# A change to a kernel

A Trainium2 kernel in raw Bass. Each change is traced through the code before it is run; then its result is given, and at the end why.

## The inputs

From the reference program:

~~~python
D_MODEL = 1024
BATCH = 1
SEQ = 512
DEPTH = 1
DEC_BATCH = 1
DEC_SEQ = 256
PAST_LEN = 128
SSM_EXPAND = 2
D_INNER = SSM_EXPAND * D_MODEL
SSM_HEAD_DIM = 64
SSM_HEADS = D_INNER // SSM_HEAD_DIM
SSM_GROUPS = 8
HEADS_PER_GROUP = SSM_HEADS // SSM_GROUPS
D_STATE = 128
CONV_K = 5
CHUNK = 128
CONV_CH = D_INNER + 2 * SSM_GROUPS * D_STATE
DT_MIN = 1e-3
DT_MAX = 1e-1
POOL_WIDTH = D_MODEL
POOL_WINDOWS = (2, 4, 8, 16)
POOL_GROUPS = len(POOL_WINDOWS)
POOL_GROUP_DIM = POOL_WIDTH // POOL_GROUPS
N_EXPERTS = 16
CAPACITY_FACTOR = 2
EXPERT_FF = 2816
EPS = 1e-6
IN_COLS = D_INNER + CONV_CH + 2 * SSM_HEADS + POOL_WIDTH + 2 * D_MODEL
kernel_name = "hybrid_ssd_pool_ec_encoder"
~~~

The reference program's inputs, by name, type and shape:

~~~text
x_prompt: float32 [1, 512, 1024]
x_sample: float32 [1, 256, 1024]
norm_mix_w: float32 [1, 1024]
w_in: float32 [1, 1024, 9280]
conv_w: float32 [1, 5, 4096]
conv_b: float32 [1, 4096]
dt_bias_f: float32 [1, 32]
dt_bias_b: float32 [1, 32]
a_log_f: float32 [1, 32]
a_log_b: float32 [1, 32]
d_skip: float32 [1, 32]
ssm_norm_w: float32 [1, 2048]
w_ssm_out: float32 [1, 2048, 1024]
w_pool: float32 [1, 4, 256, 256]
pool_scale: float32 [1, 1024]
w_o: float32 [1, 1024, 1024]
norm_ffn_w: float32 [1, 1024]
w_router: float32 [1, 1024, 16]
w_gate: float32 [1, 16, 1024, 2816]
w_up: float32 [1, 16, 1024, 2816]
w_down: float32 [1, 16, 2816, 1024]
norm_final_w: float32 [1024]
~~~

## The kernel

This version passes the check below. Parts that the changes do not touch are left out, as marked.

~~~python
from contextlib import ExitStack
import concourse.bass as bass
from concourse import mybir
F32 = mybir.dt.float32
F32R = mybir.dt.float32r
I32 = mybir.dt.int32
ALU = mybir.AluOpType
ACT = mybir.ActivationFunctionType
AX_X = mybir.AxisListType.X
P = 128
D = 1024
KD = D // P
SEQS = (512, 256)
T = sum(SEQS)
NT = T // P
NTP = SEQS[0] // P
G = 8
H = 4
HD = 64
GW = H * HD
NH = 2 * G * H
# ... lines 22 to 27 stand in the diff
POOL_IN = PB + SEQS[0] + 2 * PB + SEQS[1] + PB
E = 16
CAPS = tuple(2 * s // E for s in SEQS)
SLOTS = sum(CAPS)
FT = 2816 // P
UNITS = (2,) * 5 + (1,) + (2,) * 5 + (1,)
NU = len(UNITS)
RAW = 3
# ... lines 36 to 43 stand in the diff
BWD_STATE = {2: 0, 1: 1, 0: 2, 4: 3}
def chunk_col(c):
    return c * P + (4 if c >= NTP else 0)
def heads(ap):
    return ap.rearrange("p (h w) -> p h w", h=H)
def per_head(ap):
    return ap.unsqueeze(2).to_broadcast([P, H, HD])
class Steps:
    def __init__(self, eng, sem, base=0):
        self.eng, self.sem, self.base, self.n = eng, sem, base, 0
    def __call__(self, ins):
        ins.then_inc(self.sem, 1)
        self.n += 1
        self.eng.wait_ge(self.sem, self.base + self.n)
class Alloc:
    def __init__(self, nc, ctx):
        self.nc, self.ctx = nc, ctx
    def sb(self, name, shape, dt=F32):
        return self.ctx.enter_context(self.nc.sbuf_tensor(name, shape, dt))
    def ps(self, name, shape):
        return self.ctx.enter_context(self.nc.psum_tensor(name, shape, F32))
    def sem(self, name):
        return self.ctx.enter_context(self.nc.semaphore(name))
    def sems(self, *names):
        return [self.sem(n) for n in names]
def prepare(nc, A, cst, hT, head_tab, acs):
    with ExitStack() as ctx:
        a = Alloc(nc, ctx)
        ident, tri_f, tri_b, ones, neg_half = cst
# ... lines 73 to 80 left out
        bias = a.sb("bias", [P, NH])
        alog = a.sb("alog", [P, NH])
        ea = a.sb("ea", [P, NH])
        v, r, e, z, q, p, dt, dA, acum, tot, tmp = (a.sb(f"h_{n}", [P, NT, NH])
# ... lines 85 to 93 left out
        m_x, m_xT, m_small, m_const, m_acs = a.sems("m_x", "m_xT", "m_small", "m_const", "m_acs")
        s_ssq, s_rstd, s_diag, s_bc, s_hT = a.sems("s_ssq", "s_rstd", "s_diag", "s_bc", "s_hT")
        s_dt, s_dve, s_act, s_cum, s_cumT, s_copy = a.sems("s_dt", "s_dve", "s_act", "s_cum", "s_cumT", "s_copy")
        s_neg, s_absv, s_ones, s_dA, s_de = a.sems("s_neg", "s_absv", "s_ones", "s_dA", "s_de")
        def cum(t):
            return t[:, 0:NT * NH].rearrange("p (c n) -> p c n", c=NT)
        def by_group(t):
            return t.rearrange("p c (g x) -> p g c x", g=G)
# ... lines 102 to 124 left out
        def _(act):
# ... lines 126 to 146 left out
            act.activation(q[:], tot[:], ACT.Exp).then_inc(s_act, 1)
        @block.tensor
        def _(pe):
# ... lines 150 to 153 left out
            mm.then_inc(s_bc, 1)
            pe.wait_ge(s_hT, KD)
            pe.wait_ge(m_small, 16)
            for c in range(NT):
                for k in range(KD):
                    mm = pe.matmul(cum(p_dt)[:, c, :], hT[:, k, c * P:(c + 1) * P], wdt[:, k, :],
                                   start=(k == 0), stop=(k == KD - 1))
            mm.then_inc(s_dt, 1)
            pe.wait_ge(s_dA, 3)
            for c in range(NT):
                for t, w in ((p_f, tri_f), (p_b, tri_b), (p_tot, ones)):
                    mm = pe.matmul(cum(t)[:, c, :], w[:], dA[:, c, :], start=True, stop=True)
            mm.then_inc(s_cum, 1)
            for d, (t, w) in enumerate(((p_bc, tri_f), (p_T, tri_b))):
                for c in range(NT):
                    mm = pe.matmul(t[0:G * H, c * P:(c + 1) * P], dAd[:, d, c, :], w[:],
                                   start=True, stop=True)
                mm.then_inc(s_cumT, 1)
        @block.vector
        def _(dve):
            dve.wait_ge(m_const, 96)
            dve.wait_ge(s_rstd, 2)
            for c in range(NT):
                ins = dve.tensor_scalar(diag[:, c, :], ident[:], rstd[:, c:c + 1], None, ALU.mult)
            ins.then_inc(s_diag, 1)
            dve.wait_ge(m_xT, 16)
            dve.wait_ge(s_bc, 1)
            for k in range(KD):
                dve.scalar_tensor_tensor(out=hT[:, k, :], in0=xT[:, k, :], scalar=nmix[:, k:k + 1],
                                         in1=p_bc[:, 0:T], op0=ALU.mult, op1=ALU.mult).then_inc(s_hT, 1)
# ... lines 184 to 206 left out
            dve.tensor_copy(head_tab[:, :, DT], by_group(dt[:]))
            dve.wait_ge(s_cum, 1)
            dve.tensor_copy(by_dir(acum[:], 0), by_dir(cum(p_f), 0))
# ... lines 210 to 216 stand in the diff
            dve.wait_ge(s_act, 5)
            dve.tensor_copy(head_tab[:, :, DS], by_group(z[:]))
            dve.tensor_copy(head_tab[:, :, DC], by_group(q[:]))
def mixer(nc, A, cst, hT, head_tab, acs, ys):
    with ExitStack() as ctx:
# ... lines 222 to 234 stand in the diff
        xtok = a.sb("xtok", [P, NT, GW])
        btok = a.sb("btok", [P, NT, P])
        cbm = a.sb("cbm", [P, NT, 2, P])
        xdt = a.sb("xdt", [P, NT, 2, GW])
# ... lines 239 to 246 stand in the diff
        sqj = a.sb("sqj", [P, GW])
        ssq = a.sb("ssqg", [P, NT])
        rstd = a.sb("rstdg", [P, NT])
        yt = a.sb("yt", [P, 2, T])
        pp = [a.ps(f"pp{i}", [P, 1024]) for i in range(2)]
# ... lines 252 to 269 stand in the diff
            return isinstance(g, int) and g == 0
        block = ctx.enter_context(nc.Block())
# ... lines 272 to 278 stand in the diff
            with sp.Fori(1, G) as g:
                for j in range(4):
                    sp.wait_ge(s_proj, 6 * g + (j - 5))
                    sp.dma_start(wx[:, j], A["w_x"][g, j]).then_inc(s_wx[j], 16)
                sp.wait_ge(s_proj, 6 * g)
                sp.dma_start(wz[:], A["w_z"][g]).then_inc(s_wz, 16)
# ... lines 285 to 298 stand in the diff
                pool.sem_inc(s_go, 1)
                for lo, hi in ((0, NTP), (NTP, NT)):
                    col = chunk_col(lo)
                    ins = pool.tensor_copy(ct[:, lo:hi, :].rearrange("p c n -> p (c n)"),
                                           u[:, 3, col:col + (hi - lo) * P])
                ins.then_inc(s_ct, 1)
# ... lines 305 to 320 stand in the diff
                rs = Steps(pool, s_rs, 2 * gs)
                rs(pool.tensor_scalar(ssq[:], ssq[:], 1.0 / GW, EPS, ALU.mult, ALU.add))
                rs(pool.tensor_tensor(rstd[:], ssq[:], neg_half[:], ALU.pow))
            pool.memset(pad[:], 0.0).then_inc(s_zero, 1)
            ssd(0)
            with pool.Fori(1, G) as gs:
                ssd(gs)
        @block.scalar
# ... lines 329 to 338 stand in the diff
                    act.wait_ge(s_u, 4 * g + (j - 1))
                act.activation(th[:, j % 2, :], u[:, j, :], ACT.Tanh).then_inc(s_tanh, 1)
            def tanh_z(g, j):
# ... lines 342 to 361 stand in the diff
                    act.wait_ge(s_rs, 2 * gs)
# ... lines 363 to 472 stand in the diff
                    pe.matmul(poff[:, 0, :], ct[:, c, :], st[:, FWD_STATE[c], 0, :], start=True, stop=True)
                if c in BWD_STATE:
                    pe.matmul(poff[:, 1, :], ct[:, c, :], st[:, BWD_STATE[c], 1, :], start=True, stop=True)
# ... lines 476 to 520 stand in the diff
                if j == 0 and not is0(g):
                    dve.wait_ge(s_tr, 6 * g)
                    dve.wait_ge(s_ct, g)
# ... lines 524 to 533 stand in the diff
                        tap(ins)
                ins.then_inc(s_conv, 1)
            def silu(g, j):
                dve.wait_ge(s_tanh, 4 * g + (j + 1))
                dve.wait_ge(s_conv, 4 * g + (j + 1))
                dve.scalar_tensor_tensor(out=u[:, j, :], in0=th[:, j % 2, :], scalar=1.0, in1=u[:, j, :],
                                         op0=ALU.add, op1=ALU.mult).then_inc(s_u, 1)
            def gate(g, j):
                lo, hi = (0, NTP) if j == 4 else (NTP, NT)
                dve.wait_ge(s_zt, 2 * g + (j - 3))
                flat = zs[:, lo:hi, :].rearrange("p c w -> p (c w)")
                dve.scalar_tensor_tensor(out=flat, in0=flat, scalar=1.0, in1=pp[j % 2][:, 0:(hi - lo) * GW],
                                         op0=ALU.add, op1=ALU.mult).then_inc(s_zs, 1)
            def conv_params(g):
                if not is0(g):
                    dve.wait_ge(s_conv, 4 * g)
                dve.tensor_scalar(conv_par[:].unsqueeze(1), conv_tab[:, bass.ds(g, 1), :], 0.5, None, ALU.mult)\
                   .then_inc(s_cpar, 1)
                dve.wait_ge(s_cpar, g + 1)
# ... lines 553 to 601 stand in the diff
                dve.wait_ge(s_xdt, 6 * gs + (c + 1))
                dirs = [d for d, have in enumerate((FWD_STATE, BWD_STATE)) if c in have]
                for d in dirs:
                    ins = dve.tensor_tensor(heads(off[:, d, :]), heads(poff[:, d, :]),
# ... lines 606 to 612 stand in the diff
                dve.wait_ge(s_yc, 6 * gs + (c + 1))
                dve.wait_ge(s_zs, 2 * gs + 2)
                dve.scalar_tensor_tensor(out=y[:, c, :], in0=y[:, c, :], scalar=0.5, in1=zs[:, c, :],
                                         op0=ALU.mult, op1=ALU.mult).then_inc(s_yz, 1)
            def normed(gs):
                dve.wait_ge(s_rs, 2 * gs + 2)
                dve.wait_ge(s_yz, 6 * gs + NT)
                for c in range(NT):
# ... lines 621 to 670 stand in the diff
            for j in range(4):
                conv(0, j)
                silu(0, j)
            gate(0, 4)
            gate(0, 5)
            both(1, 0)
# ... lines 677 to 679 left out
def merge(nc, A, hT, ys, mT):
    with ExitStack() as ctx:
        a = Alloc(nc, ctx)
        yT = a.sb("yT", [P, G, 2, T])
        wg = a.sb("wg", [P, 6, KD, P])
# ... lines 685 to 690 stand in the diff
        pooled = a.sb("pooled", [P, 2, T])
        ya = a.sb("ya", [P, 2, T])
        ta = a.sb("ta", [P, 2, T])
# ... lines 694 to 700 stand in the diff
        s_mm, s_ev, s_zero, s_win, s_pool, s_half, s_out, s_mg = a.sems(
            "q_mm", "q_ev", "q_zero", "q_win", "q_pool", "q_half", "q_out", "q_mg")
        U, YA, GA, MX, GB = range(5)
        steps = sum(len(WINDOWS[:q + 1]) for q in range(NQ))
        block = ctx.enter_context(nc.Block())
# ... lines 706 to 711 stand in the diff
                        order = (U, GA, GB)[j // 2]
                        sp.wait_ge(s_mm, 10 * (q - 1) + 2 * order + j % 2 + 1)
                    sp.dma_start(wg[:, j], A["w_g"][q, j]).then_inc(s_wg[j], 16)
                    if j == 1:
# ... lines 716 to 719 left out
                        if q == 0:
                            sp.dma_start(yT[:], ys.rearrange("g p i t -> p g i t")).then_inc(m_y, 16)
# ... lines 722 to 726 left out
                        sp.dma_start(icnt[:], A["icnt"][q].partition_broadcast(P)).then_inc(m_ic, 16)
        @block.tensor
        def _(pe):
            n = 0
            def product(lhs, rhs, count):
# ... lines 732 to 734 left out
                for n0, n1 in ((0, SEQS[0]), (SEQS[0], T)):
                    for k in range(count):
                        mm = pe.matmul(pq[n % 4][:, n0:n1], lhs(k), rhs(k)[:, n0:n1],
                                       start=(k == 0), stop=(k == count - 1))
                mm.then_inc(s_mm, 1)
                n += 1
            for q in range(NQ):
# ... lines 742 to 748 stand in the diff
                for i in range(2):
                    pe.wait_ge(s_wg[2 + i], 16 * (q + 1))
                    product(lambda k: wg[:, 2 + i, k, :], lambda k: hT[:, k, :], KD)
# ... lines 752 to 759 left out
        def _(act):
# ... lines 761 to 763 left out
            for q in range(NQ):
                for kind in range(5):
# ... lines 766 to 769 left out
                    for i in range(2):
                        act.wait_ge(s_mm, n + 1)
                        src = pq[n % 4]
                        if kind == U:
                            act.activation(up[:, i, PB:PB + SEQS[0]], src[:, 0:SEQS[0]], ACT.Copy)
                            ins = act.activation(up[:, i, 3 * PB + SEQS[0]:3 * PB + T], src[:, SEQS[0]:T], ACT.Copy)
                        elif kind == YA:
                            ins = act.activation(ya[:, i, :], src[:, 0:T], ACT.Copy)
                        elif kind == MX:
                            ins = act.activation(mx[:, i, :], src[:, 0:T], ACT.Copy,
                                                 scale=pscale[:, 2 * q + i:2 * q + i + 1])
                        else:
                            dst = ta if kind == GA else tb
                            ins = act.activation(dst[:, i, :], src[:, 0:T], ACT.Tanh, scale=0.5)
                        ins.then_inc(s_ev, 1)
                        n += 1
        @block.gpsimd
        def _(pool):
            pool.memset(up[:], 0.0).then_inc(s_zero, 1)
            done = 0
            for q in range(NQ):
# ... lines 791 to 794 left out
                for s in range(q + 1):
# ... lines 796 to 800 left out
                    pool.tensor_tensor(dst[:, :, 0:length], src[:, :, 0:length], src[:, :, shift:shift + length],
                                       ALU.add).then_inc(s_win, 1)
                    done += 1
                    src = dst
        @block.vector
# ... lines 806 to 811 stand in the diff
                dve.wait_ge(s_win, done)
                dve.wait_ge(s_ev, 10 * q + 2)
                dve.wait_ge(m_ic, 16 * (q + 1))
# ... lines 815 to 818 left out
                for lo, hi, border in parts:
                    n = hi - lo
                    ins = dve.tensor_tensor(pooled[:, :, lo:hi], src[:, :, lo + border - half:lo + border - half + n],
                                            icnt[:, lo:hi].unsqueeze(1).to_broadcast([P, 2, n]), ALU.mult)
                ins.then_inc(s_out, 1)
                chained += 1
                dve.wait_ge(s_out, chained)
                for lo, hi, border in parts:
                    ins = dve.tensor_tensor(pooled[:, :, lo:hi], pooled[:, :, lo:hi],
                                            up[:, :, lo + border:hi + border], ALU.subtract)
                ins.then_inc(s_pool, 1)
                dve.wait_ge(s_ev, 10 * q + 2 * GA + 2)
                ins = dve.scalar_tensor_tensor(out=ya[:], in0=ta[:], scalar=1.0, in1=ya[:], op0=ALU.add, op1=ALU.mult)
                ins.then_inc(s_out, 1)
                dve.wait_ge(s_ev, 10 * q + 2 * GB + 2)
                ins = dve.scalar_tensor_tensor(out=mx[:], in0=tb[:], scalar=1.0, in1=mx[:], op0=ALU.add, op1=ALU.mult)
                ins.then_inc(s_out, 1)
                chained += 2
                dve.wait_ge(s_out, chained)
                dve.scalar_tensor_tensor(out=mT[:, 2 * q:2 * q + 2, :], in0=ya[:], scalar=0.5, in1=mx[:],
                                         op0=ALU.mult, op1=ALU.add).then_inc(s_mg, 1)
def router(nc, A, cst, mT, h2, xa, idx, aff):
    with ExitStack() as ctx:
        a = Alloc(nc, ctx)
        ident, tri_f, tri_b, ones, neg_half = cst
# ... lines 844 to 856 left out
        ROWS = 32 + E
# ... lines 858 to 873 left out
        m_c, s_st, r_wo = a.sems("m_c", "r_st", "r_wo")
# ... lines 875 to 1054 left out
        ident = cst[0]
# ... lines 1056 to 1086 left out
        turned = p_x[:].rearrange("p (k s) -> p k s", k=KD)[:, :, 0:SLOTS]
# ... lines 1088 to 1223 left out
            def turn(e, u):
                n = NU * e + u
                pe.wait_ge(s_hid, n + 3)
                pe.wait_ge(s_hl, n + 1)
                for i in range(UNITS[u]):
                    mm = pe.transpose(p_h[u % 2][:, i * SLOTS:(i + 1) * SLOTS], hid[:, u % 2, i * P:(i + 1) * P],
                                      ident[0:SLOTS, 0:SLOTS])
                mm.then_inc(s_t, 1)
# ... lines 1232 to 1314 left out
    ys = nc.dram_tensor("ys", (G, P, 2, T), F32).ap()
# ... lines 1316 to 1319 left out
        cst = [a.sb(n, [P, P]) for n in ("ident", "tri_f", "tri_b", "ones")] + [a.sb("neg_half", [P, NT])]
# ... lines 1321 to 1324 left out
            hT = m.sb("hT", [P, KD, T])
            with ExitStack() as front:
                head_tab = Alloc(nc, front).sb("head_tab", [P, G, 5, NT, 2 * H])
# ... lines 1328 to 1334 left out
def kernel(**inputs):
# ... lines 1336 to 1359 left out
    nw = w["ssm_norm_w"][0].reshape(G, 2, P).transpose(2, 0, 1)
    skip = np.broadcast_to(w["d_skip"][0].reshape(1, G, H), (P, G, H))
    gate = w["w_gate"][0].reshape(E, KD, P, FT, P)
# ... lines 1363 to 1381 left out
    arrays = {
        "x": x.reshape(NT, P, D),
        "xT": x.T.reshape(KD, P, T).transpose(1, 0, 2),
        "norm_mix": w["norm_mix_w"][0].reshape(KD, P).T,
        "w_dt": dtw.transpose(0, 1, 3, 2, 4).reshape(P, KD, NH),
        "dt_bias": by_head(w["dt_bias_f"][0], w["dt_bias_b"][0]),
        "a_log": by_head(w["a_log_f"][0], w["a_log_b"][0]),
# ... lines 1389 to 1395 stand in the diff
        "pool_scale": w["pool_scale"][0].reshape(KD, P).T,
        "w_o": w["w_o"][0].reshape(KD, P, D).transpose(1, 0, 2),
        "norm_ffn": w["norm_ffn_w"][0],
        "w_router": w["w_router"][0].reshape(KD, P, E).transpose(1, 0, 2),
# ... lines 1400 to 1410 left out
    A = {k[3:]: nc.dram_tensor(k, v.shape, _mybir.dt.from_np(v.dtype), kind="ExternalInput").ap()
         for k, v in arrays.items()}
# ... lines 1413 to 1416 left out
~~~

## The check

Each version is built for the chip and then run in the instruction-level simulator with its race detector on. The run must end, and the outputs must be finite and agree with the reference within bounds. A version can fail by a data race, a semaphore race, a deadlock, NaN or inf, wrong values, a read of memory that it has not written, or a refusal by the build. The simulator fills memory that was never written with NaN and refuses most reads of bytes that still belong to an earlier tile.

## Change 1, to the kernel above

~~~diff
--- before.py
+++ after.py
@@ -22,6 +22,7 @@
 TAPS = 5
 CONV_IN = 2 + SEQS[0] + 4 + SEQS[1] + 2
 CONV_OUT = CONV_IN - (TAPS - 1)
+PARTS = 4 * 3 + NT
 NQ = 4
 WINDOWS = (2, 4, 8, 16)
 PB = 8
@@ -36,8 +37,9 @@
 UT = max(UNITS)
 UW = UT * P * (2 * KD + KD)
 EPS = 1e-6
-ACUM, DT, DTDE, DS, DC = range(5)
+NACUM, DT, DTDE, DS, DC = range(5)
 LOG_TERMS = 9
+DEC = 3
 STATE_STEPS = ((0, 3), (1, 2), (2, 1), (4, 5))
 STATE_FROM = (None, 0, 1, None)
 FWD_STATE = {1: 0, 2: 1, 3: 2, 5: 3}
@@ -210,7 +212,7 @@
             dve.tensor_copy(by_dir(acum[:], 1), by_dir(cum(p_b), 1))
             chain(dve.tensor_copy(tot[:], cum(p_tot)))
             dve.tensor_tensor(v[:], tot[:], acum[:], ALU.subtract).then_inc(s_de, 1)
-            dve.tensor_copy(head_tab[:, :, ACUM], by_group(acum[:]))
+            dve.tensor_scalar(head_tab[:, :, NACUM], by_group(acum[:]), -1.0, None, ALU.mult)
             dve.wait_ge(s_act, 3)
             chain(dve.tensor_tensor(p[:], v[:], dt[:], ALU.mult))
             dve.tensor_copy(head_tab[:, :, DTDE], by_group(p[:]))
@@ -222,13 +224,13 @@
         a = Alloc(nc, ctx)
         ident, tri_f, tri_b, ones, neg_half = cst
         conv_tab = a.sb("conv_tab", [P, G, 4 * (TAPS + 1)])
-        out_tab = a.sb("out_tab", [P, G, 2 + H])
+        skip_tab = a.sb("skip_tab", [P, G, H])
         conv_par = a.sb("conv_par", [P, 4 * (TAPS + 1)])
-        out_par = a.sb("out_par", [P, 2 + H])
+        skip = a.sb("skip", [P, H])
         head_par = a.sb("head_par", [P, 5, NT, 2 * H])
         wx = a.sb("wx", [P, 4, KD, P])
         wz = a.sb("wz", [P, KD, GW])
-        pad = a.sb("pad", [P, 4, CONV_IN])
+        pad = a.sb("pad", [P, 2, CONV_IN])
         u = a.sb("u", [P, 4, CONV_OUT])
         th = a.sb("th", [P, 2, CONV_OUT])
         ct = a.sb("ct", [P, NT, P])
@@ -239,8 +241,7 @@
         xw = a.sb("xw", [P, NT, 2, GW])
         st = a.sb("st", [P, len(STATE_STEPS), 2, GW])
         stt = a.sb("stt", [P, 2, GW])
-        bc = a.sb("bc", [P, 2, 2, H, P])
-        dec = a.sb("dec", [P, 2, 2, H, P])
+        dec = a.sb("dec", [P, DEC, 2, H, P])
         zs = a.sb("zs", [P, NT, GW])
         y = a.sb("y", [P, NT, GW])
         off = a.sb("off", [P, 2, GW])
@@ -252,18 +253,18 @@
         ptr = a.ps("ptr", [P, 3, P])
         pst = a.ps("pst", [P, 2, GW])
         poff = a.ps("poff", [P, 2, GW])
-        pdy = a.ps("pdy", [P, 2 * GW])
-        pdg, pyt = pdy[:, 0:GW], pdy[:, GW:2 * GW]
-        pcb = pdy[:, 0:P]
+        pdg = a.ps("pdg", [P, GW])
+        pyt = pst[:, 0, :]
+        pcb = (pdg[:, 0:P], poff[:, 0, 0:P])
         m_par, s_wz, s_ysp = a.sems("m_par", "s_wz", "s_ysp")
         s_wx = a.sems(*[f"s_wx{j}" for j in range(4)])
-        s_bc = a.sems("s_bc0", "s_bc1")
+        s_bc = a.sems(*[f"s_bc{i}" for i in range(DEC)])
         s_zero, s_go, s_hpar, s_cpar = a.sems("s_zero", "s_go", "s_hpar", "s_cpar")
         s_proj, s_pad, s_tap, s_conv, s_tanh, s_u = a.sems("s_proj", "s_pad", "s_tap", "s_conv", "s_tanh", "s_u")
         s_zt, s_zs = a.sems("s_zt", "s_zs")
         s_tr, s_xb, s_cbm, s_ct, s_xdt = a.sems("s_tr", "s_xb", "s_cbm", "s_ct", "s_xdt")
         s_ust, s_stm, s_st = a.sems("s_ust", "s_stm", "s_st")
-        s_seg, s_exp, s_m, s_y = a.sems("s_seg", "s_exp", "s_m", "s_y")
+        s_exp, s_m, s_y = a.sems("s_exp", "s_m", "s_y")
         s_ycs, s_yc, s_yz = a.sems("s_ycs", "s_yc", "s_yz")
         s_sq, s_rs, s_yn, s_yt, s_yte = a.sems("s_sq", "s_rs", "s_yn", "s_yt", "s_yte")
         def is0(g):
@@ -272,7 +273,7 @@
         @block.sync
         def _(sp):
             sp.dma_start(conv_tab[:], A["conv_tab"]).then_inc(m_par, 16)
-            sp.dma_start(out_tab[:], A["out_tab"]).then_inc(m_par, 16)
+            sp.dma_start(skip_tab[:], A["d_skip"]).then_inc(m_par, 16)
             for j in range(4):
                 sp.dma_start(wx[:, j], A["w_x"][0, j]).then_inc(s_wx[j], 16)
             sp.dma_start(wz[:], A["w_z"][0]).then_inc(s_wz, 16)
@@ -285,14 +286,14 @@
         @block.gpsimd
         def _(pool):
             def load_bc(gs, c):
-                if not (is0(gs) and c < 2):
-                    pool.wait_ge(s_seg, 6 * gs + (c - 1))
-                pool.dma_start(bc[:, c % 2].rearrange("p d h l -> p (d h) l"),
+                if not (is0(gs) and c < DEC):
+                    pool.wait_ge(s_y, 6 * gs + (c - DEC + 1))
+                pool.dma_start(dec[:, c % DEC].rearrange("p d h l -> p (d h) l"),
                                acs[bass.ds(gs * 2 * H, 2 * H), c * P:(c + 1) * P].partition_broadcast(P))\
-                    .then_inc(s_bc[c % 2], 16)
+                    .then_inc(s_bc[c % DEC], 16)
             def ssd(gs):
-                load_bc(gs, 0)
-                load_bc(gs, 1)
+                for c in range(DEC):
+                    load_bc(gs, c)
                 pool.wait_ge(s_u, 4 * gs + 4)
                 if not is0(gs):
                     pool.wait_ge(s_y, 6 * gs)
@@ -305,16 +306,17 @@
                 pool.wait_ge(s_hpar, gs + 1)
                 if not is0(gs):
                     pool.wait_ge(s_ust, 4 * gs)
-                    pool.wait_ge(s_yt, 6 * gs)
                 for c in range(NT):
                     pool.wait_ge(s_xb, 6 * gs + (c + 1))
                     for d in range(2):
                         for dst, kind in ((xdt, DT), (xw, DTDE)):
                             pool.tensor_tensor(heads(dst[:, c, d, :]), heads(xtok[:, c, :]),
                                                per_head(head_par[:, kind, c, d * H:(d + 1) * H]), ALU.mult)
-                    pool.tensor_tensor(heads(y[:, c, :]), heads(xtok[:, c, :]), per_head(out_par[:, 2:2 + H]),
+                    if not is0(gs):
+                        pool.wait_ge(s_yt, 6 * gs + (c - 5))
+                    pool.tensor_tensor(heads(y[:, c, :]), heads(xtok[:, c, :]), per_head(skip[:]),
                                        ALU.mult).then_inc(s_xdt, 1)
-                for c in range(2, NT):
+                for c in range(DEC, NT):
                     load_bc(gs, c)
                 pool.wait_ge(s_sq, 6 * gs + NT)
                 pool.sem_inc(s_go, 1)
@@ -329,10 +331,11 @@
         def _(act):
             def to_pad(g, j):
                 act.wait_ge(s_proj, 6 * g + (j + 1))
-                if not is0(g):
-                    act.wait_ge(s_conv, 4 * g + (j - 3))
-                act.activation(pad[:, j, 2:2 + SEQS[0]], pp[j % 2][:, 0:SEQS[0]], ACT.Copy)
-                act.activation(pad[:, j, 6 + SEQS[0]:6 + T], pp[j % 2][:, SEQS[0]:T], ACT.Copy).then_inc(s_pad, 1)
+                if not (is0(g) and j < 2):
+                    act.wait_ge(s_conv, 4 * g + (j - 1))
+                act.activation(pad[:, j % 2, 2:2 + SEQS[0]], pp[j % 2][:, 0:SEQS[0]], ACT.Copy)
+                act.activation(pad[:, j % 2, 6 + SEQS[0]:6 + T], pp[j % 2][:, SEQS[0]:T], ACT.Copy)\
+                   .then_inc(s_pad, 1)
             def tanh_conv(g, j):
                 act.wait_ge(s_conv, 4 * g + (j + 1))
                 if not (is0(g) and j < 2):
@@ -342,20 +345,25 @@
                 lo, hi = (0, NTP) if j == 4 else (NTP, NT)
                 act.wait_ge(s_proj, 6 * g + (j + 1))
                 if not is0(g):
-                    act.wait_ge(s_yz, 6 * g)
+                    act.wait_ge(s_yz, 6 * g + (hi - NT))
                 act.activation(zs[:, lo:hi, :].rearrange("p c w -> p (c w)"), pp[j % 2][:, 0:(hi - lo) * GW],
                                ACT.Tanh, scale=0.5).then_inc(s_zt, 1)
-            def rows(gs):
-                if not is0(gs):
+            def rows(gs, c):
+                if c == 0 and not is0(gs):
                     act.wait_ge(s_xdt, 6 * gs)
                     act.wait_ge(s_ust, 4 * gs)
-                for c in range(NT):
-                    act.wait_ge(s_tr, 6 * gs + (c + 1))
-                    act.activation(xtok[:, c, :], ptr[:, 0:2, :].rearrange("p a b -> p (a b)"), ACT.Copy)
-                    act.activation(btok[:, c, :], ptr[:, 2, :], ACT.Copy).then_inc(s_xb, 1)
+                act.wait_ge(s_tr, 6 * gs + (c + 1))
+                act.activation(xtok[:, c, :], ptr[:, 0:2, :].rearrange("p a b -> p (a b)"), ACT.Copy)
+                act.activation(btok[:, c, :], ptr[:, 2, :], ACT.Copy).then_inc(s_xb, 1)
             def decay(gs, c):
-                act.wait_ge(s_seg, 6 * gs + (c + 1))
-                act.activation(dec[:, c % 2], dec[:, c % 2], ACT.Exp).then_inc(s_exp, 1)
+                act.wait_ge(s_bc[c % DEC], 16 * NT // DEC * gs + 16 * (c // DEC + 1))
+                act.wait_ge(s_hpar, gs + 1)
+                for d in range(2):
+                    for h in range(H):
+                        x = d * H + h
+                        ins = act.activation(dec[:, c % DEC, d, h, :], dec[:, c % DEC, d, h, :], ACT.Exp,
+                                             bias=head_par[:, NACUM, c, x:x + 1])
+                ins.then_inc(s_exp, 1)
             def square(gs, c):
                 act.wait_ge(s_yz, 6 * gs + (c + 1))
                 if c == 0 and not is0(gs):
@@ -363,110 +371,122 @@
                 if not (is0(gs) and c == 0):
                     act.wait_ge(s_sq, 6 * gs + c)
                 act.activation(sqj[:], y[:, c, :], ACT.Square, accum_out=ssq[:, c:c + 1]).then_inc(s_sq, 1)
-            def y_out(gs):
-                act.wait_ge(s_hpar, gs + 1)
-                if not is0(gs):
-                    act.wait_ge(s_ysp, 16 * gs)
-                for c in range(NT):
-                    act.wait_ge(s_yt, 6 * gs + (c + 1))
-                    for i in range(2):
-                        ins = act.activation(yt[:, i, c * P:(c + 1) * P], pyt[:, i * P:(i + 1) * P], ACT.Copy,
-                                             scale=out_par[:, i:i + 1])
-                    ins.then_inc(s_yte, 1)
-                act.wait_ge(s_yte, 6 * gs + NT)
-                act.dma_start(ys[gs], yt[:]).then_inc(s_ysp, 16)
-            def both(g, gs):
-                rows(gs)
+            def y_out(gy, c):
+                if c == 0 and not is0(gy):
+                    act.wait_ge(s_ysp, 16 * gy)
+                act.wait_ge(s_yt, 6 * gy + (c + 1))
+                act.activation(yt[:, :, c * P:(c + 1) * P], pyt.rearrange("p (i n) -> p i n", i=2), ACT.Copy)\
+                   .then_inc(s_yte, 1)
+                if c == NT - 1:
+                    act.wait_ge(s_yte, 6 * gy + NT)
+                    act.dma_start(ys[bass.ds(gy, 1)].rearrange("o p i t -> p (o i) t"), yt[:]).then_inc(s_ysp, 16)
+            def both(g, gs, gy):
+                def turned(c):
+                    if gy is not None:
+                        y_out(gy, c)
+                    rows(gs, c)
+                def ahead(step, j):
+                    if g is not None:
+                        step(g, j)
+                turned(0)
+                turned(1)
                 decay(gs, 0)
+                turned(2)
+                ahead(to_pad, 0)
+                turned(3)
                 decay(gs, 1)
-                if g is not None:
-                    to_pad(g, 0)
-                    tanh_conv(g, 0)
-                    to_pad(g, 1)
+                turned(4)
+                ahead(tanh_conv, 0)
+                turned(5)
+                ahead(to_pad, 1)
+                decay(gs, 2)
+                ahead(tanh_conv, 1)
+                ahead(to_pad, 2)
+                ahead(tanh_conv, 2)
+                decay(gs, 3)
                 square(gs, 0)
-                decay(gs, 2)
-                if g is not None:
-                    tanh_conv(g, 1)
+                decay(gs, 4)
+                ahead(to_pad, 3)
                 square(gs, 1)
-                decay(gs, 3)
-                if g is not None:
-                    to_pad(g, 2)
+                ahead(tanh_conv, 3)
+                decay(gs, 5)
                 square(gs, 2)
-                decay(gs, 4)
-                if g is not None:
-                    tanh_conv(g, 2)
                 square(gs, 3)
-                decay(gs, 5)
-                if g is not None:
-                    to_pad(g, 3)
+                ahead(tanh_z, 4)
                 square(gs, 4)
-                if g is not None:
-                    tanh_conv(g, 3)
                 square(gs, 5)
-                if g is not None:
-                    tanh_z(g, 4)
-                y_out(gs)
-                if g is not None:
-                    tanh_z(g, 5)
+                ahead(tanh_z, 5)
             act.wait_ge(s_zero, 1)
             for j in range(4):
                 to_pad(0, j)
                 tanh_conv(0, j)
             tanh_z(0, 4)
             tanh_z(0, 5)
-            both(1, 0)
+            both(1, 0, None)
             with act.Fori(2, G) as g:
-                both(g, g - 1)
-            both(None, G - 1)
+                both(g, g - 1, g - 2)
+            both(None, G - 1, G - 2)
+            for c in range(NT):
+                y_out(G - 1, c)
             act.wait_ge(s_ysp, 16 * G)
         @block.tensor
         def _(pe):
-            def project(g, j):
-                if j >= 2:
-                    pe.wait_ge(s_pad, 4 * g + (j - 1))
-                elif not is0(g):
-                    pe.wait_ge(s_zs, 2 * g + (j - 1))
+            def project(g, n):
+                j, part = divmod(n, 3) if n < 12 else ((4, n - 12) if n < 16 else (5, n - 16))
+                last = part == (2, 2, 2, 2, 3, 1)[j]
+                if part == 0:
+                    if j >= 2:
+                        pe.wait_ge(s_pad, 4 * g + (j - 1))
+                    elif not is0(g):
+                        pe.wait_ge(s_zs, 2 * g + (j - 1))
+                    if j < 4:
+                        pe.wait_ge(s_wx[j], 16 * g + 16)
+                    else:
+                        pe.wait_ge(s_wz, 16 * g + 16)
                 if j < 4:
-                    pe.wait_ge(s_wx[j], 16 * g + 16)
-                    for n0, n1 in ((0, SEQS[0]), (SEQS[0], T)):
-                        for k in range(KD):
-                            mm = pe.matmul(pp[j % 2][:, n0:n1], wx[:, j, k, :], hT[:, k, n0:n1],
-                                           start=(k == 0), stop=(k == KD - 1))
+                    n0, n1 = (SEQS[0], T) if last else (0, SEQS[0])
+                    ks = range(KD) if last else range(part * KD // 2, (part + 1) * KD // 2)
+                    for k in ks:
+                        mm = pe.matmul(pp[j % 2][:, n0:n1], wx[:, j, k, :], hT[:, k, n0:n1],
+                                       start=(k == 0), stop=(k == KD - 1))
                 else:
-                    pe.wait_ge(s_wz, 16 * g + 16)
-                    lo, hi = (0, NTP) if j == 4 else (NTP, NT)
-                    for c in range(lo, hi):
-                        for k in range(KD):
-                            mm = pe.matmul(pp[j % 2][:, (c - lo) * GW:(c - lo + 1) * GW],
-                                           hT[:, k, c * P:(c + 1) * P], wz[:, k, :],
-                                           start=(k == 0), stop=(k == KD - 1))
-                mm.then_inc(s_proj, 1)
-            def turn(gs):
-                pe.wait_ge(s_u, 4 * gs + 4)
-                for c in range(NT):
-                    if not (is0(gs) and c == 0):
-                        pe.wait_ge(s_xb, 6 * gs + c)
-                        pe.wait_ge(s_cbm, 6 * gs + c)
-                    col = chunk_col(c)
-                    for j in range(3):
-                        pe.transpose(ptr[:, j, :], u[:, j, col:col + P], ident[:])
-                    if c == 0 and not is0(gs):
+                    c = part + (0 if j == 4 else NTP)
+                    for k in range(KD):
+                        mm = pe.matmul(pp[j % 2][:, part * GW:(part + 1) * GW],
+                                       hT[:, k, c * P:(c + 1) * P], wz[:, k, :],
+                                       start=(k == 0), stop=(k == KD - 1))
+                if last:
+                    mm.then_inc(s_proj, 1)
+            def turn(gs, c):
+                if c == 0:
+                    pe.wait_ge(s_u, 4 * gs + 4)
+                    if not is0(gs):
+                        pe.wait_ge(s_yc, 6 * gs)
+                if not (is0(gs) and c == 0):
+                    pe.wait_ge(s_xb, 6 * gs + c)
+                if not (is0(gs) and c < 2):
+                    pe.wait_ge(s_cbm, 6 * gs + (c - 1))
+                col = chunk_col(c)
+                for j in range(3):
+                    pe.transpose(ptr[:, j, :], u[:, j, col:col + P], ident[:])
+                pe.matmul(pcb[c % 2], u[:, 2, col:col + P], u[:, 3, col:col + P], start=True, stop=True)\
+                  .then_inc(s_tr, 1)
+            def states(gs, k):
+                if k == 0:
+                    pe.wait_ge(s_xdt, 6 * gs + NT)
+                    pe.wait_ge(s_xb, 6 * gs + NT)
+                    if not is0(gs):
                         pe.wait_ge(s_yte, 6 * gs)
-                    pe.matmul(pcb, u[:, 2, col:col + P], u[:, 3, col:col + P], start=True, stop=True)\
-                      .then_inc(s_tr, 1)
-            def states(gs):
-                pe.wait_ge(s_xdt, 6 * gs + NT)
-                pe.wait_ge(s_xb, 6 * gs + NT)
-                for k, chunks in enumerate(STATE_STEPS):
-                    if not (is0(gs) and k == 0):
-                        pe.wait_ge(s_st, 4 * gs + k)
-                    for d, c in enumerate(chunks):
-                        mm = pe.matmul(pst[:, d, :], btok[:, c, :], xw[:, c, d, :], start=True, stop=True)
-                    mm.then_inc(s_ust, 1)
+                if not (is0(gs) and k == 0):
+                    pe.wait_ge(s_st, 4 * gs + k)
+                for d, c in enumerate(STATE_STEPS[k]):
+                    mm = pe.matmul(pst[:, d, :], btok[:, c, :], xw[:, c, d, :], start=True, stop=True)
+                mm.then_inc(s_ust, 1)
             def output(gs, c):
                 if c == 0:
                     pe.wait_ge(s_ct, gs + 1)
                     pe.wait_ge(s_st, 4 * gs + 4)
+                    pe.wait_ge(s_cbm, 6 * gs + NT)
                 if not (is0(gs) and c == 0):
                     pe.wait_ge(s_yc, 6 * gs + c)
                 if c in FWD_STATE:
@@ -476,45 +496,37 @@
                 pe.wait_ge(s_m, 6 * gs + (c + 1))
                 for h in range(H):
                     for d in range(2):
-                        mm = pe.matmul(pdg[:, h * HD:(h + 1) * HD], dec[:, c % 2, d, h, :],
+                        mm = pe.matmul(pdg[:, h * HD:(h + 1) * HD], dec[:, c % DEC, d, h, :],
                                        xdt[:, c, d, h * HD:(h + 1) * HD], start=(d == 0), stop=(d == 1))
                 mm.then_inc(s_y, 1)
-            def turn_y(gs):
-                pe.wait_ge(s_yn, gs + 1)
+            def turn_y(gy, c):
+                if c == 0:
+                    pe.wait_ge(s_yn, gy + 1)
+                    pe.wait_ge(s_st, 4 * gy + 4)
+                if not (is0(gy) and c == 0):
+                    pe.wait_ge(s_yte, 6 * gy + c)
+                for i in range(2):
+                    mm = pe.transpose(pyt[:, i * P:(i + 1) * P], y[:, c, i * P:(i + 1) * P], ident[:])
+                mm.then_inc(s_yt, 1)
+            def both(g, gs, gy):
+                steps = []
                 for c in range(NT):
-                    if not (is0(gs) and c == 0):
-                        pe.wait_ge(s_yte, 6 * gs + c)
-                    for i in range(2):
-                        mm = pe.transpose(pyt[:, i * P:(i + 1) * P], y[:, c, i * P:(i + 1) * P], ident[:])
-                    mm.then_inc(s_yt, 1)
-            def both(g, gs):
-                turn(gs)
-                if g is not None:
-                    project(g, 0)
-                states(gs)
-                if g is not None:
-                    project(g, 1)
-                output(gs, 0)
-                output(gs, 1)
-                if g is not None:
-                    project(g, 2)
-                output(gs, 2)
-                output(gs, 3)
-                if g is not None:
-                    project(g, 3)
-                output(gs, 4)
-                output(gs, 5)
-                if g is not None:
-                    project(g, 4)
-                turn_y(gs)
-                if g is not None:
-                    project(g, 5)
-            for j in range(6):
-                project(0, j)
-            both(1, 0)
+                    steps.append([(turn, gs, c)] if gy is None else [(turn_y, gy, c), (turn, gs, c)])
+                steps += [[(states, gs, k)] for k in range(len(STATE_STEPS))]
+                steps += [[(output, gs, c)] for c in range(NT)]
+                for n in range(PARTS):
+                    for step, group, m in steps[n] if n < len(steps) else ():
+                        step(group, m)
+                    if g is not None:
+                        project(g, n)
+            for n in range(PARTS):
+                project(0, n)
+            both(1, 0, None)
             with pe.Fori(2, G) as g:
-                both(g, g - 1)
-            both(None, G - 1)
+                both(g, g - 1, g - 2)
+            both(None, G - 1, G - 2)
+            for c in range(NT):
+                turn_y(G - 1, c)
         @block.vector
         def _(dve):
             def conv(g, j):
@@ -524,10 +536,10 @@
                 dve.wait_ge(s_pad, 4 * g + (j + 1))
                 w0 = j * (TAPS + 1)
                 tap = Steps(dve, s_tap, (TAPS - 1) * (4 * g + j))
-                tap(dve.tensor_scalar(u[:, j, :], pad[:, j, 0:CONV_OUT], conv_par[:, w0:w0 + 1],
+                tap(dve.tensor_scalar(u[:, j, :], pad[:, j % 2, 0:CONV_OUT], conv_par[:, w0:w0 + 1],
                                       conv_par[:, w0 + TAPS:w0 + TAPS + 1], ALU.mult, ALU.add))
                 for k in range(1, TAPS):
-                    ins = dve.scalar_tensor_tensor(out=u[:, j, :], in0=pad[:, j, k:k + CONV_OUT],
+                    ins = dve.scalar_tensor_tensor(out=u[:, j, :], in0=pad[:, j % 2, k:k + CONV_OUT],
                                                    scalar=conv_par[:, w0 + k:w0 + k + 1], in1=u[:, j, :],
                                                    op0=ALU.mult, op1=ALU.add)
                     if k < TAPS - 1:
@@ -553,49 +565,40 @@
             def head_params(gs):
                 if not is0(gs):
                     dve.wait_ge(s_xdt, 6 * gs)
-                    dve.wait_ge(s_yte, 6 * gs)
-                dve.tensor_copy(out_par[:].unsqueeze(1), out_tab[:, bass.ds(gs, 1), :])
+                    dve.wait_ge(s_exp, 6 * gs)
+                dve.tensor_copy(skip[:].unsqueeze(1), skip_tab[:, bass.ds(gs, 1), :])
                 dve.tensor_copy(head_par[:].rearrange("p k c x -> p (k c x)").unsqueeze(1),
                                 head_tab[:].rearrange("p g k c x -> p g (k c x)")[:, bass.ds(gs, 1), :])\
                    .then_inc(s_hpar, 1)
                 dve.wait_ge(s_hpar, gs + 1)
-            def masked_cb(gs):
-                for c in range(NT):
-                    dve.wait_ge(s_tr, 6 * gs + (c + 1))
-                    dve.tensor_tensor(cbm[:, c, 0, :], pcb, tri_f[:], ALU.mult)
-                    dve.tensor_tensor(cbm[:, c, 1, :], pcb, tri_b[:], ALU.mult).then_inc(s_cbm, 1)
-            def seg(gs, c):
-                dve.wait_ge(s_bc[c % 2], 48 * gs + 16 * (c // 2 + 1))
-                if not (is0(gs) and c < 2):
-                    dve.wait_ge(s_y, 6 * gs + (c - 1))
-                for d in range(2):
-                    for h in range(H):
-                        ins = dve.tensor_scalar(dec[:, c % 2, d, h, :], bc[:, c % 2, d, h, :],
-                                                head_par[:, ACUM, c, d * H + h:d * H + h + 1], 0.0,
-                                                ALU.subtract, ALU.min)
-                ins.then_inc(s_seg, 1)
+            def masked_cb(gs, c):
+                dve.wait_ge(s_tr, 6 * gs + (c + 1))
+                if c == 0 and not is0(gs):
+                    dve.wait_ge(s_m, 6 * gs)
+                dve.tensor_tensor(cbm[:, c, 0, :], pcb[c % 2], tri_f[:], ALU.mult)
+                dve.tensor_tensor(cbm[:, c, 1, :], pcb[c % 2], tri_b[:], ALU.mult).then_inc(s_cbm, 1)
             def decayed(gs, c):
                 dve.wait_ge(s_exp, 6 * gs + (c + 1))
                 dve.wait_ge(s_cbm, 6 * gs + (c + 1))
                 for d in range(2):
-                    ins = dve.tensor_tensor(dec[:, c % 2, d], dec[:, c % 2, d],
-                                            cbm[:, c, d, :].unsqueeze(1).to_broadcast([P, H, P]), ALU.mult)
+                    ins = dve.scalar_tensor_tensor(out=dec[:, c % DEC, d], in0=dec[:, c % DEC, d], scalar=1.0,
+                                                   in1=cbm[:, c, d, :].unsqueeze(1).to_broadcast([P, H, P]),
+                                                   op0=ALU.min, op1=ALU.mult)
                 ins.then_inc(s_m, 1)
-            def carry(gs):
-                if not is0(gs):
+            def carry(gs, k):
+                if k == 0 and not is0(gs):
                     dve.wait_ge(s_y, 6 * gs)
-                for k, chunks in enumerate(STATE_STEPS):
-                    dve.wait_ge(s_ust, 4 * gs + (k + 1))
-                    if STATE_FROM[k] is None:
-                        dve.tensor_copy(st[:, k], pst[:]).then_inc(s_st, 1)
-                        continue
-                    dve.wait_ge(s_st, 4 * gs + k)
-                    for d, c in enumerate(chunks):
-                        ins = dve.tensor_tensor(heads(stt[:, d, :]), heads(st[:, STATE_FROM[k], d, :]),
-                                                per_head(head_par[:, DC, c, d * H:(d + 1) * H]), ALU.mult)
-                    ins.then_inc(s_stm, 1)
-                    dve.wait_ge(s_stm, 2 * gs + k)
-                    dve.tensor_tensor(st[:, k], stt[:], pst[:], ALU.add).then_inc(s_st, 1)
+                dve.wait_ge(s_ust, 4 * gs + (k + 1))
+                if STATE_FROM[k] is None:
+                    dve.tensor_copy(st[:, k], pst[:]).then_inc(s_st, 1)
+                    return
+                dve.wait_ge(s_st, 4 * gs + k)
+                for d, c in enumerate(STATE_STEPS[k]):
+                    ins = dve.tensor_tensor(heads(stt[:, d, :]), heads(st[:, STATE_FROM[k], d, :]),
+                                            per_head(head_par[:, DC, c, d * H:(d + 1) * H]), ALU.mult)
+                ins.then_inc(s_stm, 1)
+                dve.wait_ge(s_stm, 2 * gs + k)
+                dve.tensor_tensor(st[:, k], stt[:], pst[:], ALU.add).then_inc(s_st, 1)
             N_YCS = sum(2 + (c in FWD_STATE) + (c in BWD_STATE) - 1 for c in range(NT))
             def combine(gs, c, ycs):
                 dve.wait_ge(s_y, 6 * gs + (c + 1))
@@ -606,7 +609,7 @@
                                             per_head(head_par[:, DS, c, d * H:(d + 1) * H]), ALU.mult)
                 ins.then_inc(s_ycs, 1)
                 ycs.n += 1
-                ycs(dve.tensor_tensor(y[:, c, :], y[:, c, :], pdg, ALU.add))
+                ycs(dve.tensor_tensor(y[:, c, :], y[:, c, :], pdg[:], ALU.add))
                 for d in dirs[:-1]:
                     ycs(dve.tensor_tensor(y[:, c, :], y[:, c, :], off[:, d, :], ALU.add))
                 dve.tensor_tensor(y[:, c, :], y[:, c, :], off[:, dirs[-1], :], ALU.add).then_inc(s_yc, 1)
@@ -621,50 +624,46 @@
                     ins = dve.tensor_scalar(y[:, c, :], y[:, c, :], rstd[:, c:c + 1], None, ALU.mult)
                 ins.then_inc(s_yn, 1)
             def both(g, gs):
+                ycs = Steps(dve, s_ycs, N_YCS * gs)
+                def ahead(step, j):
+                    if g is not None:
+                        step(g, j)
                 if g is not None:
                     conv_params(g)
                 head_params(gs)
-                ycs = Steps(dve, s_ycs, N_YCS * gs)
-                masked_cb(gs)
-                seg(gs, 0)
-                seg(gs, 1)
-                if g is not None:
-                    conv(g, 0)
-                carry(gs)
+                masked_cb(gs, 0)
+                masked_cb(gs, 1)
+                masked_cb(gs, 2)
+                ahead(conv, 0)
+                masked_cb(gs, 3)
+                masked_cb(gs, 4)
+                ahead(silu, 0)
+                masked_cb(gs, 5)
+                ahead(conv, 1)
                 decayed(gs, 0)
-                if g is not None:
-                    silu(g, 0)
+                carry(gs, 0)
+                ahead(silu, 1)
                 decayed(gs, 1)
+                carry(gs, 1)
+                decayed(gs, 2)
+                carry(gs, 2)
+                ahead(conv, 2)
+                carry(gs, 3)
+                ahead(silu, 2)
                 combine(gs, 0, ycs)
-                seg(gs, 2)
-                if g is not None:
-                    conv(g, 1)
+                decayed(gs, 3)
                 combine(gs, 1, ycs)
-                seg(gs, 3)
-                decayed(gs, 2)
-                if g is not None:
-                    silu(g, 1)
-                decayed(gs, 3)
+                ahead(conv, 3)
+                decayed(gs, 4)
                 combine(gs, 2, ycs)
-                seg(gs, 4)
-                if g is not None:
-                    conv(g, 2)
+                ahead(silu, 3)
+                decayed(gs, 5)
                 combine(gs, 3, ycs)
-                seg(gs, 5)
-                decayed(gs, 4)
-                if g is not None:
-                    silu(g, 2)
-                decayed(gs, 5)
+                ahead(gate, 4)
                 combine(gs, 4, ycs)
-                if g is not None:
-                    conv(g, 3)
                 combine(gs, 5, ycs)
-                if g is not None:
-                    silu(g, 3)
-                    gate(g, 4)
+                ahead(gate, 5)
                 normed(gs)
-                if g is not None:
-                    gate(g, 5)
                 assert ycs.n == N_YCS
             dve.wait_ge(m_par, 32)
             conv_params(0)
@@ -685,6 +684,7 @@
         ws = a.sb("ws", [P, 2, 2 * G, P])
         wpl = a.sb("wpl", [P, 2, 2 * P])
         pscale = a.sb("pscale", [P, KD])
+        nw = a.sb("nw", [P, 2 * G])
         icnt = a.sb("icnt", [P, T])
         up = a.sb("up", [P, 2, POOL_IN])
         win = [a.sb(f"win{i}", [P, 2, POOL_IN]) for i in range(2)]
@@ -694,7 +694,7 @@
         mx = a.sb("mx", [P, 2, T])
         tb = a.sb("tb", [P, 2, T])
         pq = [a.ps(f"pq{i}", [P, 1024]) for i in range(4)]
-        m_y, m_ps, m_ic = a.sems("m_y", "m_ps", "m_ic")
+        m_y, m_ps, m_ic, m_nw, s_yn = a.sems("m_y", "m_ps", "m_ic", "m_nw", "q_yn")
         s_wg = a.sems(*[f"s_wg{j}" for j in range(6)])
         s_ws = a.sems("s_ws0", "s_ws1")
         s_wp = a.sem("s_wp")
@@ -706,6 +706,7 @@
         @block.sync
         def _(sp):
             sp.dma_start(pscale[:], A["pool_scale"]).then_inc(m_ps, 16)
+            sp.dma_start(nw[:], A["ssm_norm"]).then_inc(m_nw, 16)
             for q in range(NQ):
                 for j in range(6):
                     if q:
@@ -742,7 +743,7 @@
                 for i in range(2):
                     pe.wait_ge(s_wg[i], 16 * (q + 1))
                     product(lambda k: wg[:, i, k, :], lambda k: hT[:, k, :], KD)
-                pe.wait_ge(m_y, 16)
+                pe.wait_ge(s_yn, 2 * G)
                 for i in range(2):
                     pe.wait_ge(s_ws[i], 16 * (q + 1))
                     product(lambda k: ws[:, i, k, :], lambda k: yT[:, k // 2, k % 2, :], 2 * G)
@@ -806,6 +807,11 @@
         def _(dve):
             dve.wait_ge(m_ps, 16)
             dve.tensor_scalar(pscale[:], pscale[:], 0.5, None, ALU.mult).then_inc(s_half, 1)
+            dve.wait_ge(m_nw, 16)
+            dve.wait_ge(m_y, 16)
+            for i in range(2 * G):
+                dve.tensor_scalar(yT[:, i // 2, i % 2, :], yT[:, i // 2, i % 2, :], nw[:, i:i + 1], None, ALU.mult)\
+                   .then_inc(s_yn, 1)
             done = chained = merged = 0
             for q in range(NQ):
                 done += q + 1
@@ -1389,7 +1395,8 @@
         "w_x": np.concatenate([xs, b, c], axis=3).transpose(2, 3, 0, 1, 4),
         "w_z": z.transpose(2, 0, 1, 3),
         "conv_tab": conv_tab,
-        "out_tab": np.concatenate([nw, skip], axis=2),
+        "d_skip": skip,
+        "ssm_norm": nw.reshape(P, 2 * G),
         "w_g": np.concatenate(pool_in, axis=3).transpose(2, 3, 0, 1, 4),
         "w_s": w["w_ssm_out"][0].reshape(2 * G, P, KD, P).transpose(2, 1, 0, 3),
         "w_p": w["w_pool"][0].reshape(NQ, 2, P, 2 * P).transpose(0, 2, 1, 3),
~~~

### Trace

**Step 1. The hunks, in order.**
- Constants: `PARTS = 4 * 3 + NT` = 18, `DEC = 3`, and `ACUM` becomes `NACUM`.
- `prepare`: `head_tab` now holds minus acum.
- Mixer SBUF: `skip_tab`/`skip` replace `out_tab`/`out_par`, `pad` shrinks to 2 slots, `bc` goes, `dec` has 3 slots.
- PSUM: `pdg` is a tensor alone, `pyt` is `pst[:, 0, :]`, `pcb` is a pair in `pdg` and `poff`.
- Semaphores: three `s_bc`, no `s_seg`.
- Pool: `load_bc` writes `dec`, and the `s_yt` wait becomes per chunk.
- ACT: `to_pad` slot j % 2, `rows` per chunk, `decay` with bias, `y_out` a group late, `both` reordered.
- PE: `project` in parts, `turn`/`turn_y` per chunk, `states` per step k, `both` interleaved.
- DVE: `conv` pad slot, `masked_cb` per chunk and `carry` per step k, `seg` gone, `decayed` with min, `both` reordered.
- `merge`: `nw` scales `yT`, with new semaphores `m_nw` and `q_yn`. The arrays are renamed to match.

**Step 2. The decay table and its slots.** The DMA for chunk c lands in `dec[:, c % DEC]`. Is the slot free? `load_bc` waits `s_y` at 6·gs + c − 2. For c = 3 and gs = 0 that is 1, the output of chunk 0, which is the last reader of slot 0. For c = 0 and gs = 1 it is 4, the output of chunk 3. Both name the right reader. The consumer waits `16 * NT // DEC * gs + 16 * (c // DEC + 1)` = 32·gs + 16 or 32, and each semaphore gets two DMAs a group. The second is issued only after the first was consumed, so partial increments of two DMAs cannot mix.

**Step 3. Sign and overflow of the decay.** Before, the exponent was `bc - acum`, capped at 0. Now Exp takes `dec + NACUM`, the same difference, uncapped. The masked triangle may be large, even inf, since the a_log values are not printed. `op0=ALU.min` with 1.0 comes before the multiply by `cbm`, so an inf becomes 1 and then meets a zero of the mask. Nothing non-finite leaves `decayed`; an inf inside `dec` on the way stays possible and cannot be settled from these lines.

**Step 4. Shared PSUM.** `pyt` now lies in `pst`. `states(gs, 0)` waits `s_yte` at 6·gs, all six evacuations of group gs − 1. `turn_y(gy, 0)` waits `s_st` at 4·gy + 4, the last `carry` read of that group. `pcb` lies in `pdg` and `poff`: `turn(gs, 0)` waits `s_yc` at 6·gs, and `output(gs, 0)` waits `s_cbm` at 6·gs + 6. Those aliases are ordered in both directions. The Trainium skill says that a start matmul clears bits over the whole bank. The halves of `project` for `pp` columns 0 to 511 keep a bank to themselves between parts, since the interleaved steps write other tensors.

**Step 5. `y`, `skip` and `head_par`.** The pool write of `y[:, c, :]` waits `s_yt` at 6·gs + c − 5; `turn_y(gs − 1, c)` brings it to 6·(gs − 1) + c + 1, the same number. `head_params` waits `s_xdt` and `s_exp` at 6·gs, which cover the pool readers and the new ACT bias reader. `y_out` no longer reads `out_par`, so its dropped wait is not needed.

**Step 6. Can the reordered queues all proceed? First trip of `both`: g = 1, gs = 0.** The DVE order is `conv_params(1)`, `head_params(0)`, `masked_cb` 0, 1, 2, then `ahead(conv, 0)`, then `masked_cb` 3.

`conv(1, 0)` begins with unchanged lines: `if j == 0 and not is0(g): dve.wait_ge(s_tr, 6 * g)`. `is0(1)` is false, so the wait is `s_tr` ≥ 6. Before the change, all six `masked_cb` calls stood ahead of it.

Who raises `s_tr`? Only the matmul at the end of `turn`, once per chunk. Six needs `turn(0, 5)`.

**Step 7. Run the PE queue to that point.** `turn(0, c)` waits `s_xb` at c and, for c ≥ 2, `s_cbm` at c − 1.
- c = 0 and 1: no `s_cbm` wait. `s_tr` reaches 2.
- c = 2: `s_cbm` ≥ 1, from `masked_cb(0)`. `s_tr` = 3.
- c = 3: `s_cbm` ≥ 2. `s_tr` = 4.
- c = 4: `s_cbm` ≥ 3, from `masked_cb(2)`, which waits only for `s_tr` ≥ 3. `s_tr` = 5.
- c = 5: `s_cbm` ≥ 4, which only `masked_cb(0, 3)` can give.

`masked_cb(0, 3)` stands behind `conv(1, 0)` on the DVE queue, and that one holds for `s_tr` ≥ 6. PE holds `turn(0, 5)` with `s_tr` at 5 and `s_cbm` at 3. Could anything else raise either? `s_cbm` is incremented only in `masked_cb`, and `s_tr` only in `turn`. Neither queue can step past its wait.

**Step 8. Does something stop the run earlier?** ACT reaches `turned(3)` through `to_pad(1, 0)`, which needs `s_proj` ≥ 7; PE gives that at part n = 2, after `turn(0, 2)`. Its other wait, `s_conv` ≥ 3, was met in the prologue. `project(1, 3)` needs `s_zs` ≥ 2, from `gate(0, 5)` before `both`. `decay(0, 0)` and `decay(0, 1)` need the first loads and `s_hpar` = 1, both issued. `turned(4)` then gives `s_xb` = 5, and ACT stops in `tanh_conv(1, 0)` on `s_conv` ≥ 5, which `conv(1, 0)` would raise. Pool holds for `s_xb` ≥ 6. All compute queues stand still.

**Step 9. The rest, briefly.** `project` parts: n = 0 to 11 give j = 0 to 3 in threes, 12 to 15 give j = 4, 16 and 17 give j = 5, with `last` at part 2, 3 and 1. There are 16 steps against 18 parts. In `merge`, PE waits `s_yn` ≥ 16, the number of scalings. The merge of a size-one `o` with `i` in `ys[bass.ds(gy, 1)]` is a size-preserving view; the printed lines show no refusal.

**Step 10. Weighing.** The wait cycle between `conv(1, 0)` and `turn(0, 5)` does not depend on timing: the DVE needs the sixth turn, and the sixth turn needs the fourth mask. An inf in `dec` is only possible. The forecast is a deadlock in the first `both`.

Verdict before the run: it deadlocks (chance of passing: 3 in 100).

### Result

The version produced NaN or inf.

~~~text
NonfiniteError: dt.float32@dec_set:[[3072, 128], [1, 128]]_acted has 39 nonfinite elements, 0.238037109375%
~~~

## Trying a fix

The message names 128 columns on 128 partitions, written by an activation into `dec`, whose row is 3 · 1024 = 3072 elements; 39 of 16384 are nonfinite. Step 3 left this open: `decay` takes Exp of `dec` plus `NACUM` without the old cap at 0, so masked elements likely overflow, and `ALU.min` in `decayed` comes too late. Capping `dec` at acum before Exp keeps the bias on ACT: the DVE forms max(-dec, NACUM), and Exp uses scale -1. Two wait cycles must go too. Steps 6 and 7 show `conv(1, 0)` ahead of `masked_cb(0, 3)`. Likewise `gate(1, 4)` needs `project(1, 15)`, behind `output(0, 5)`, which waits for `combine(0, 4)`, queued after that gate.

~~~diff
--- before.py
+++ after.py
@@ -265,5 +265,5 @@
         s_tr, s_xb, s_cbm, s_ct, s_xdt = a.sems("s_tr", "s_xb", "s_cbm", "s_ct", "s_xdt")
         s_ust, s_stm, s_st = a.sems("s_ust", "s_stm", "s_st")
-        s_exp, s_m, s_y = a.sems("s_exp", "s_m", "s_y")
+        s_cap, s_exp, s_m, s_y = a.sems("s_cap", "s_exp", "s_m", "s_y")
         s_ycs, s_yc, s_yz = a.sems("s_ycs", "s_yc", "s_yz")
         s_sq, s_rs, s_yn, s_yt, s_yte = a.sems("s_sq", "s_rs", "s_yn", "s_yt", "s_yte")
@@ -357,5 +357,5 @@
                 act.activation(btok[:, c, :], ptr[:, 2, :], ACT.Copy).then_inc(s_xb, 1)
             def decay(gs, c):
-                act.wait_ge(s_bc[c % DEC], 16 * NT // DEC * gs + 16 * (c // DEC + 1))
+                act.wait_ge(s_cap, 6 * gs + (c + 1))
                 act.wait_ge(s_hpar, gs + 1)
                 for d in range(2):
@@ -363,5 +363,5 @@
                         x = d * H + h
                         ins = act.activation(dec[:, c % DEC, d, h, :], dec[:, c % DEC, d, h, :], ACT.Exp,
-                                             bias=head_par[:, NACUM, c, x:x + 1])
+                                             bias=head_par[:, NACUM, c, x:x + 1], scale=-1.0)
                 ins.then_inc(s_exp, 1)
             def square(gs, c):
@@ -578,4 +578,11 @@
                 dve.tensor_tensor(cbm[:, c, 0, :], pcb[c % 2], tri_f[:], ALU.mult)
                 dve.tensor_tensor(cbm[:, c, 1, :], pcb[c % 2], tri_b[:], ALU.mult).then_inc(s_cbm, 1)
+            def cap(gs, c):
+                dve.wait_ge(s_bc[c % DEC], 16 * NT // DEC * gs + 16 * (c // DEC + 1))
+                for d in range(2):
+                    nacum = head_par[:, NACUM, c, d * H:(d + 1) * H].unsqueeze(2).to_broadcast([P, H, P])
+                    ins = dve.scalar_tensor_tensor(out=dec[:, c % DEC, d], in0=dec[:, c % DEC, d], scalar=-1.0,
+                                                   in1=nacum, op0=ALU.mult, op1=ALU.max)
+                ins.then_inc(s_cap, 1)
             def decayed(gs, c):
                 dve.wait_ge(s_exp, 6 * gs + (c + 1))
@@ -632,9 +639,11 @@
                     conv_params(g)
                 head_params(gs)
+                for c in range(DEC):
+                    cap(gs, c)
                 masked_cb(gs, 0)
                 masked_cb(gs, 1)
                 masked_cb(gs, 2)
+                masked_cb(gs, 3)
                 ahead(conv, 0)
-                masked_cb(gs, 3)
                 masked_cb(gs, 4)
                 ahead(silu, 0)
@@ -652,14 +661,17 @@
                 ahead(silu, 2)
                 combine(gs, 0, ycs)
+                cap(gs, 3)
                 decayed(gs, 3)
                 combine(gs, 1, ycs)
+                cap(gs, 4)
                 ahead(conv, 3)
                 decayed(gs, 4)
                 combine(gs, 2, ycs)
+                cap(gs, 5)
                 ahead(silu, 3)
                 decayed(gs, 5)
                 combine(gs, 3, ycs)
+                combine(gs, 4, ycs)
                 ahead(gate, 4)
-                combine(gs, 4, ycs)
                 combine(gs, 5, ycs)
                 ahead(gate, 5)
~~~

Every exponent is now min(dec, acum) minus acum, at most 0, so Exp stays finite and kept elements hold their values. `s_cap` rises six times a group, and each `cap` precedes every DVE wait that depends on its `decay`; `cap(gs, 4)` stands before `conv(g, 3)` for that reason. Both wait cycles are gone. The remaining risks are a refused broadcast operand, a third queue cycle or a race in the new interleaving, none of which was reached before. Chance of passing: 80 in 100.

The patched version passed the check.

The pass confirms that the cap removes the overflow and that the new order completes; it cures the fault for the check and was not run on a chip. That masked elements overflow rests on left-out values. No run tested either reordering alone. The patch puts two operations a chunk back on the DVE, adds a semaphore wait on the DVE before Exp, and gives up some lookahead of `conv` and `gate`. With exponents at most 0 the late `ALU.min` with 1.0 is redundant but for the error of Exp itself.

## Why change 1 failed

The rule comes from the check: NaN or inf is a failure, and the message shows it applied to what an activation writes, not only to what leaves the masked product. Before the change, `seg` met it with `ALU.min` and 0.0 ahead of Exp.

A second rule concerns the queues, which run in order: a wait must not stand ahead of the instruction that its own producer waits for. Before the change all `masked_cb` calls stood ahead of `conv(g, 0)`, and `combine(gs, 4, ycs)` ahead of `gate(g, 4)`.

The overflow alone likely harms no result on a chip: the Trainium skill's page "ScalarE: Activation LUTs" says that out-of-range inputs are clamped, and the min and the mask then remove the value. That is not run.

On a chip. Only the checker objects to this; by the code and the pages no harm to the result on a chip follows (not run).

The trace in hindsight. Step 3 had the place and left it: it wrote that "Nothing non-finite leaves `decayed`" and that an inf inside `dec` "cannot be settled from these lines". The diff prints the deleted cap at 0 ahead of Exp, and the stated check lists inf as a failure. Step 8 asked what stops the run earlier, but looked only at the waits of `decay(0, 0)` and `decay(0, 1)`, which ACT issues before it stalls. Step 10 then ranked the inf as "only possible", and its forecast and the verdict named the deadlock, which is not what ended the run.

The cycle of steps 6 and 7 recounts correctly, but the overflow stopped the simulator first. The patched version opens it with four masks ahead of `conv(1, 0)`, since `turn(0, 5)` needs `s_cbm` ≥ 4.

Step 9 counted 16 steps against 18 parts and stopped there. Part 15 holds both `output(0, 5)` and the last piece of `project` for j = 4, in that order. Setting this against `ahead(gate, 4)` ahead of `combine(gs, 4, ycs)` on the DVE would have shown a second cycle. No run reached either cycle.

To carry over. When a clamp is moved from before an Exp to after it, ask what Exp itself writes in the lanes that the mask discards; a check for inf on the way sees that write. Rank it against a hang by whether that Exp is issued before its engine stalls. After one wait cycle is found, walk the reordered queues to their end, for there may be another.
